# A change to a kernel

A Trainium2 kernel in raw Bass. Each change is traced through the code before it is run; then its result is given, and at the end why.

## The inputs

From the reference program:

~~~python
D_MODEL = 1024
BATCH = 1
SEQ = 1024
DEPTH = 1
MLA_HEADS = 8
QK_NOPE = 64
QK_ROPE = 32
V_HEAD = 64
Q_LORA = 256
KV_LORA = 128
ROPE_THETA = 10000.0
Q_BLOCK = 128
MLA_WIDTH = MLA_HEADS * V_HEAD
RWKV_HEADS = 8
RWKV_HEAD = 64
RWKV_WIDTH = RWKV_HEADS * RWKV_HEAD
DECAY_LORA = 64
A_LORA = 64
GATE_LORA = 128
GN_EPS = 64e-5
N_BRANCHES = 2
MIX_WIDTH = MLA_WIDTH + RWKV_WIDTH
FFN_HIDDEN = 2816
CONV_WIDTH = 3
NORM_EPS = 1e-6
MLA_COLS = Q_LORA + KV_LORA + QK_ROPE
RWKV_COLS = 3 * RWKV_WIDTH + A_LORA + 2 * DECAY_LORA + 2 * GATE_LORA
GATE_COLS = N_BRANCHES * D_MODEL
IN_COLS = MLA_COLS + RWKV_COLS + GATE_COLS
GLA_HEADS = 4
GLA_DK = 64
GLA_DV = 128
GLA_QK_WIDTH = GLA_HEADS * GLA_DK
GLA_WIDTH = GLA_HEADS * GLA_DV
GATE_RANK = 16
GATE_NORMALIZER = 16.0
CHUNK = 64
CONV_WIDTH_2 = D_MODEL // 2
CONV_GROUPS = 8
CONV_K = 3
MIX_WIDTH_2 = GLA_WIDTH + CONV_WIDTH_2
D_FF = int(math.ceil(8 * D_MODEL / 3 / 256) * 256)
COL_Q = GLA_QK_WIDTH
COL_K = GLA_QK_WIDTH
def setup_inputs(seed=0):
    out = dict(first_inputs(seed))
    for name, value in second_inputs(seed + 1).items():
        if name != "x":
            out[name + "_2"] = value
    return out
def setup_inputs(seed=0):
    import zlib
    import numpy as np
    out = dict(_drawn_inputs(seed))
    spreads = {}
    factors = {'q_a_norm_g': 8.0,
     'kv_a_norm_g': 8.0,
     'qn_norm_g': 8.0,
     'qr_norm_g': 8.0,
     'kn_norm_g': 8.0,
     'kr_norm_g': 8.0,
     'w2': 57.617,
     'ln_x_b': 14.53,
     'ffn_conv_b': 4.086,
     'b_gate_2': 8.0,
     'gla_norm_g_2': 24.45,
     'norm2_g_2': 5.06,
     'norm_f_g_2': 8.028,
     'a0': 6.959,
     'k_k': 5.621,
     'k_a': 5.123,
     'ln_x_g': 5.934,
     'norm_ffn_g': 2.739}
    for name, (base, spread) in spreads.items():
        noise = np.random.default_rng([zlib.crc32(name.encode()), seed]).standard_normal(out[name].shape)
        drawn = base * np.exp(spread * noise) if base else spread * noise
        out[name] = __import__('jax').numpy.asarray(drawn.astype(out[name].dtype))
    for name, factor in factors.items():
        out[name] = (out[name] * factor).astype(out[name].dtype)
    return out
~~~

## The kernel

This version passes the check below. Parts that the changes do not touch are left out, as marked.

~~~python
from contextlib import ExitStack
import math
import numpy as np
import concourse.bass as bass
from concourse import mybir
F32 = mybir.dt.float32
FR = mybir.dt.float32r
I32 = mybir.dt.int32
ACT = mybir.ActivationFunctionType
ALU = mybir.AluOpType
AX = mybir.AxisListType
P = 128
# ... lines 13 to 54 left out
        self.sems, self.value, self.frees, self.place, self.before, self.ends = {}, {}, {}, {}, {}, {}
# ... lines 56 to 65 left out
    def at(self, name, *key):
        if self.counting:
            return None, 1
        name, key = self.same.get((name, key), (name, key))
        return self.sems[name], self.value[name, key]
# ... lines 71 to 75 left out
    def dma(self, name, *key):
        return self.mark(name, key, 16)
# ... lines 78 to 98 left out
    def wait_ge(self, sem, value):
        if sem is not None and self.seen.get(id(sem), 0) < value:
            self.seen[id(sem)] = value
            self.e.wait_ge(sem, value)
    def sig(self, name, *key, frees=None):
        self.now = (name, key)
        if frees is not None and self.plan.counting:
            self.plan.frees.setdefault(frees, []).append(self.now)
        return self.plan.mark(name, key, 1)
# ... lines 108 to 162 left out
def v3(ap, k):
    return ap.rearrange("p (a b) -> p a b", a=k)
# ... lines 165 to 168 left out
def program(nc, a, out):
    ctx = ExitStack()
    with ctx:
        plan = Plan(nc, ctx)
        at, end, dma = plan.at, plan.end, plan.dma
        def region(st, name, n, dt=F32):
            return st.enter_context(nc.sbuf_tensor(name, [P, n], dt))[:, :]
        X, W, W1 = region(ctx, "X", 8192), region(ctx, "W", 4096), region(ctx, "W1", 2052)
        CS = region(ctx, "CS", len(CONST) * P + len(HALF) * 64 + 18)
        PC = region(ctx, "PC", sum(n for _, n in PCOLS))
        SM, OTB = region(ctx, "SM", 1024), region(ctx, "OTB", 512)
        room = ExitStack()
        HT, AR, EX = [region(room, n, w) for n, w in (("HT", 8192), ("AR", 22528), ("EX", 4096))]
# ... lines 182 to 195 left out
        ps = ctx.enter_context(nc.psum_tensor("ps", [P, 8, 512], F32))
        cst = {n: CS[:, i * P:(i + 1) * P] for i, n in enumerate(CONST)}
# ... lines 198 to 212 left out
        HT3, HH3, HL3 = v3(HT, 8), v3(HH, 8), v3(HL, 8)
# ... lines 214 to 222 left out
        GST = [W1[:, 512 * i:512 * i + 512] for i in range(4)]
        def take(pe, *key, n=1, banks=BANKS):
            b = plan.next_place(banks, key, n)[1]
            for tok in plan.releases(key):
                pe.wait_ge(*tok)
            return b
        def bank(*key):
            return plan.place.get(key, BANKS[0])[1]
# ... lines 231 to 242 left out
        def mm(pe, o, l, r, start, stop, lax=False):
            if lax:
                return pe.e.matmul(o, l, r, start=start, stop=stop, skip_group_check=True)
            return pe.e.matmul(o, l, r, start=start, stop=stop)
        def tr(pe, o, i):
            return pe.e.transpose(o, i, ident)
        def cp(e, o, x):
            return e.e.activation(o, x, ACT.Copy)
        def tt(e, o, x, y, op):
            return e.e.tensor_tensor(o, x, y, op)
        def ts(e, o, x, s1, s2, o1, o2):
            if s2 is None:
                return e.e.tensor_scalar(o, x, s1, None, o1)
            return e.e.tensor_scalar(o, x, s1, s2, o1, o2)
# ... lines 257 to 275 left out
        def norm1_pe(pe):
            pe.wait_ge(*at("dma_cst", "all"))
            for t in range(NT):
                for h in range(2):
                    b = take(pe, "norm1", t, h)
                    pe.wait_ge(*at("ve_norm1", "xs", t))
                    for j in range(4):
                        i = tr(pe, ps[:, b, j * P:(j + 1) * P], TN[t % 2][:, (4 * h + j) * P:(4 * h + j + 1) * P])
                    i.then_inc(*pe.sig("pe_norm1", t, h))
        def norm1_ve(ve):
            ve.wait_ge(*at("dma_cst", "all"))
            for t in range(NT):
                ss, xs = sm(t, 1), TN[t % 2]
                ve.wait_ge(*at("ae_norm1", "sq", t))
                ts(ve, ss, ss, 1.0 / D, EPS, ALU.mult, ALU.add).then_inc(*ve.sig("ve_norm1", "ms", t))
                ve.wait_ge(*at("ae_norm1", "rms", t))
                ve.e.reciprocal(ss, ss).then_inc(*ve.sig("ve_norm1", "rs", t))
                ve.wait_ge(*at("ve_norm1", "rs", t))
                ts(ve, xs, xt(t), ss, None, ALU.mult, None).then_inc(*ve.sig("ve_norm1", "xs", t))
# ... lines 295 to 353 left out
        def mla_pe(pe):
# ... lines 355 to 362 left out
            for t in range(NT):
                b = take(pe, "mct", t)
                pe.wait_ge(*at("ve_mla", "mcn", 2))
                for j in range(3):
                    x = tr(pe, ps[:, b, j * P:(j + 1) * P], MC3[:, t, j * P:(j + 1) * P])
# ... lines 368 to 380 left out
            for h in range(8):
                s = h % 2
                for n in range(2):
                    for g in range(2):
# ... lines 385 to 388 left out
                        for j in range(4):
                            t = 4 * g + j
                            x = tr(pe, ps[0:96, b, j * P:(j + 1) * P], K96[s][:, t, :] if n else Q4[:, t, h, :])
# ... lines 392 to 407 left out
        def mla_ve(ve):
# ... lines 409 to 411 left out
            for i, (lo, hi) in enumerate(MPARTS):
                red(ve, SSM[:, i, :], SQM3[:, :, lo:hi]).then_inc(*ve.sig("ve_mla", "ss", i))
            for i, (lo, hi) in enumerate(MPARTS):
                ve.wait_ge(*at("ve_mla", "ss", i))
                ts(ve, SSM[:, i, :], SSM[:, i, :], 1.0 / (hi - lo), EPS, ALU.mult,
                   ALU.add).then_inc(*ve.sig("ve_mla", "ms", i))
            ve.wait_ge(*at("ae_mla", "rms"))
            ve.e.reciprocal(sm(16, 24), sm(16, 24)).then_inc(*ve.sig("ve_mla", "rs"))
            ve.wait_ge(*at("ve_mla", "rs"))
            for i, (lo, hi) in enumerate(MPARTS):
                tt(ve, MC3[:, :, lo:hi], MC3[:, :, lo:hi], bl(SSM[:, i, :], hi - lo),
                   ALU.mult).then_inc(*ve.sig("ve_mla", "mcn", i))
            for t in range(NT):
# ... lines 425 to 428 left out
                ts(ve, CKT[:, t * P:(t + 1) * P], ps[:, b, 256:384], pc["g_kva"], None, ALU.mult,
# ... lines 430 to 445 left out
            for i, w in enumerate((64, 32, 64)):
                z = sm(64 + 64 * i, 64)
                ts(ve, z, z, 1.0 / w, EPS, ALU.mult, ALU.add).then_inc(*ve.sig("ve_mla", "hms", i))
# ... lines 449 to 466 left out
            for h in range(8):
                for n, dst in enumerate((HQT[h % 2], HKT[h % 2])):
# ... lines 469 to 474 left out
        def angles_ve(ve):
# ... lines 476 to 483 left out
            ts(ve, TMP, ANG, 1.0 / (2 * math.pi), magic, ALU.mult, ALU.add).then_inc(*ve.sig("ve_mla", "turns", 0))
            ve.wait_ge(*at("ve_mla", "turns", 0))
            ts(ve, TMP, TMP, -magic, None, ALU.add, None).then_inc(*ve.sig("ve_mla", "turns", 1))
            ve.wait_ge(*at("ve_mla", "turns", 1))
            for i, c in enumerate((c1, c2, 2 * math.pi - c1 - c2)):
                stt(ve, ANG, TMP, -c, ANG, ALU.mult, ALU.add).then_inc(*ve.sig("ve_mla", "ang", 1 + i))
                ve.wait_ge(*at("ve_mla", "ang", 1 + i))
            ts(ve, ANG, ANG, lim, -lim, ALU.min, ALU.max).then_inc(*ve.sig("ve_mla", "ang", "sin"))
# ... lines 492 to 494 left out
            ts(ve, TMP, TMP, -1.0, math.pi / 2, ALU.mult, ALU.add).then_inc(*ve.sig("ve_mla", "ang", "cos"))
        def mla_ae(ae):
            for t in range(NT):
                ae.wait_ge(*at("pe_mla", "mc", t))
                cp(ae, MC3[:, t, :], ps[:, bank("mc", t), 0:416]).then_inc(*ae.sig("ae_mla", "mc", t, frees=("mc", t)))
# ... lines 500 to 506 left out
            for t in range(NT):
                for hh in range(2):
                    ae.wait_ge(*at("pe_mla", "q", t, hh))
                    cp(ae, Q3[:, t, hh * 384:(hh + 1) * 384], ps[:, bank("q", t, hh), 0:384]).then_inc(
# ... lines 511 to 521 left out
            for h in range(8):
                for n, dst in enumerate((HQT[h % 2], HKT[h % 2])):
# ... lines 524 to 526 left out
                    cp(ae, dst[:, 512:1024], ps[0:96, bank("hT", h, n, 1), :]).then_inc(
# ... lines 528 to 543 left out
        def mla_sp(sp):
            gates_sp(sp, 0, 14)
            for h in range(8):
                for n, src in enumerate((HQT[h % 2], HKT[h % 2])):
# ... lines 548 to 565 left out
        def shift_pe(pe):
            mla_over(pe)
            for ft in range(16):
# ... lines 569 to 578 left out
                if 1 <= ft < 13:
                    for g in range(2):
                        b = take(pe, "uT", ft - 1, g)
                        pe.wait_ge(*at("ve_rw", "u", ft - 1))
                        for j in range(4):
                            x = tr(pe, ps[:, b, j * P:(j + 1) * P], U2[(ft - 1) % 2][:, (4 * g + j) * P:(4 * g + j + 1) * P])
                        x.then_inc(*pe.sig("pe_rw", "uT", ft - 1, g))
        def shift_ae(ae):
            mla_over(ae)
            for ft in range(16):
# ... lines 589 to 591 left out
                for h in range(2):
                    ae.wait_ge(*at("pe_rw", "proj", ft, h))
                    cp(ae, RAW[s][0:n, 1 + 512 * h:513 + 512 * h], ps[0:n, bank("rw", ft, h), :]).then_inc(
# ... lines 595 to 599 left out
                if 1 <= ft < 13:
                    for g in range(2):
                        ae.wait_ge(*at("pe_rw", "uT", ft - 1, g))
                        cp(ae, U3[:, 4 * g:4 * g + 4, (ft - 1) * P:ft * P], v3(ps[:, bank("uT", ft - 1, g), :], 4)).then_inc(
# ... lines 604 to 609 left out
        def shift_ve(ve):
# ... lines 611 to 613 left out
            ts(ve, C0, C0, -1.0, 1.0, ALU.mult, ALU.add).then_inc(*ve.sig("ve_rw", "c0"))
# ... lines 615 to 629 left out
        def shift_sp(sp):
            mla_over(sp)
            for i, (dst, src) in enumerate(((KKB, a["k_k"][0:1, :]), (KAB, a["k_a"][0:1, :]), (RKB, a["r_k"][0:1, :]),
# ... lines 633 to 639 left out
        rw_d, o_d, oa_d, g_d = a["rw_d"], a["o_d"], a["oa_d"], a["g_d"]
# ... lines 641 to 647 left out
        def prep_pe(pe):
            gates_pe(pe, 14, 16)
            pe.wait_ge(*at("dma_rows", "all"))
            for t in range(NT):
# ... lines 652 to 658 left out
                for d, sg in enumerate((sgf, sgb)):
# ... lines 660 to 677 left out
        def prep_ve(ve):
# ... lines 679 to 691 left out
            ts(ve, RN, RN, 1e-12, None, ALU.max, None).then_inc(*ve.sig("ve_rw", "rnmax"))
# ... lines 693 to 695 left out
            ts(ve, RN, RN, -1.0, None, ALU.mult, None).then_inc(*ve.sig("ve_rw", "rnneg"))
# ... lines 697 to 737 left out
            ve.close("prep", "ve")
        def prep_ge(ge):
            gates_ge(ge, 14, 16)
            for t in range(NT):
                aa, k2, kkn, bb, sgf, sgb, tm = WB[t % 2]
                ge.wait_ge(*at("ve_rw", "bb", t))
                ge.wait_ge(*at("ve_rw", "k2", t))
                ge.wait_ge(*at("ae_rw", "sig", t, "b"))
                for j, src in enumerate((U3[:, t, 0:512], k2, U3[:, t, 1024:1536], kkn, bb, sgf, sgb)):
                    x = ge.e.dma_start(rw_d[t, j], src)
                    if j < 6:
                        x.then_inc(*dma(f"dma_st{t % 2}", t, j))
                    else:
                        x.then_inc(*dma(f"dma_st{t % 2}", t))
                gates_ge(ge, 16 + 2 * t, 18 + 2 * t)
        def prep_sp(sp):
            gates_sp(sp, 14, 32)
        def prep_over(e):
            for g in ("pe", "ve", "ae"):
                e.wait_ge(*end("prep", g))
            e.wait_ge(*at("dma_st0", 6))
            e.wait_ge(*at("dma_st1", 7))
            for i in range(4):
                e.wait_ge(*at(f"dma_gst{i}", 28 + i))
        AQT = [HT[0:96, 2048 * i:2048 * i + 1024] for i in range(2)]
# ... lines 763 to 775 stand in the diff
                    yield
# ... lines 777 to 784 stand in the diff
        def att_sp(sp):
            def load(h):
                x = h % 2
# ... lines 788 to 801 stand in the diff
                    x = mm(pe, ps[:, b + j, :], AQT[h % 2][:, q * P:(q + 1) * P], AKT[h % 2][:, j * 512:(j + 1) * 512],
                           True, True)
                x.then_inc(*pe.sig("pe_att", "sc", i))
# ... lines 805 to 828 stand in the diff
                m, nb = sm(256 + i % 4, 1), sm(264 + i % 4, 1)
                b = bank("sc", i)
                ve.wait_ge(*at("pe_att", "sc", i))
# ... lines 832 to 858 stand in the diff
                ae.wait_ge(*at("ve_att", "nmax", i))
                if i >= 2:
                    ae.wait_ge(*at("pe_att", "pT", i - 2, 1))
                ae.e.activation(APB[i % 2], ps[:, b:b + 2, :].rearrange("p a b -> p (a b)"), ACT.Exp,
                                bias=sm(264 + i % 4, 1), scale=SCALE,
                                accum_out=sm(272 + i % 4, 1)).then_inc(*ae.sig("ae_att", "p", i, frees=("sc", i)))
# ... lines 865 to 882 stand in the diff
        ROWS = slice(0, 64), slice(64, 128)
        def scan_memory(d):
            left = [[r, 0] for r in ([AR[:, 0:14336], EX], [X, AR[:, 16384:22528], W])[d]]
            def part(n):
                for x in left:
                    if x[0].shape[1] - x[1] >= n:
                        x[1] += n
                        return x[0][:, x[1] - n:x[1]]
                raise RuntimeError("no room")
            def heads(n):
                return part(n).rearrange("p (h n) -> p h n", h=4)
            def pair(n):
                return part(512 if n == 2 else 256 * n).rearrange("p (a h n) -> p a h n", a=n, h=4)
            c = Scan()
            c.M4 = part(2048).rearrange("p (h c n) -> p h c n", h=4, c=4)
            c.ART = part(1024).rearrange("p (q c n) -> p q c n", q=4, c=2)
            c.BT, c.KT = v3(part(512), 4), v3(part(512), 4)
            c.E = [part(512) for _ in range(3)]
            c.Rt, c.Kt, c.Bt, c.At = c.E[0], c.E[1], part(512), part(512)
            c.r, c.k2, c.kkn, c.bb, c.sg = [part(512) for _ in range(5)]
            c.vb = [part(512) for _ in range(2)]
            c.An, c.G1, c.G2 = [heads(256) for _ in range(3)]
            c.D1, c.D2, c.D4 = [pair(2) for _ in range(3)]
            c.D8, c.XA, c.XB = [heads(256) for _ in range(3)]
# ... lines 907 to 913 stand in the diff
            c.dN, c.dT, c.g1, c.g2 = [cst[n] for n in (("DL", "DU", "G1L", "G2L") if d == 0 else ("DU", "DL", "G1U", "G2U"))]
            return c
        SC = [scan_memory(d) for d in range(2)]
        MU, VR = sm(620, 128), sm(748, 128)
        def tile_of(d, i):
            return i if d == 0 else 7 - i
        def hv(b, n=512):
            return v3(ps[:, b, 0:n], 4)
        def two(b):
            return ps[:, b, :].rearrange("p (a h n) -> p a h n", a=2, h=4)
        def by_parity(b):
            return ps[:, b:b + 2, 0:P].rearrange("p j (q n) -> p j q n", q=2)
        def even_odd(ap):
            return ap.rearrange("p (q j) n -> p j q n", j=2)
        STEPS = 13
        def scan_sp(sp, d):
            c = SC[d]
            def load(i):
                t = tile_of(d, i)
                for dst, j in ((c.sg, 5 + d), (c.r, 0), (c.k2, 1), (c.kkn, 3)):
                    sp.e.dma_start(dst, rw_d[t, j]).then_inc(*dma(f"dma_ld{d}", i, j))
                sp.e.dma_start(c.bb, rw_d[t, 4]).then_inc(*dma(f"dma_ld{d}", i))
                if i >= 2:
                    sp.wait_ge(*at(f"pe_s{d}", "S", i - 2, 1))
                sp.e.dma_start(c.vb[i % 2], rw_d[t, 2]).then_inc(*dma(f"dma_v{d}{i % 2}", i))
            for i in range(8):
# ... lines 940 to 952 left out
                sp.e.dma_start(o_d[d, tile_of(d, i)], c.OB).then_inc(*dma(f"dma_o{d}", i))
        def scan_pe(pe, d):
            c, PEs, VEs, AEs, GEs = SC[d], f"pe_s{d}", f"ve_s{d}", f"ae_s{d}", f"ge_s{d}"
            src, dst = ROWS[d], ROWS[1 - d]
            def diag(b, c0, lhs, rhs):
                for h in range(4):
                    for js in ROWS:
                        x = mm(pe, ps[js, b, c0 + 64 * h:c0 + 64 * h + 64], lhs[js, h, :], rhs[js, h, :], True, True)
                return x
            def kinds(i, u, q):
                p = 2 * u + q
                bs = [take(pe, PEs, "M", i, u, 2 * q + j) for j in range(2)]
                for c0, lhs in ((0, c.BT), (256, c.KT)):
                    for j, rows in enumerate(ROWS):
# ... lines 967 to 970 left out
            for i in range(8):
# ... lines 972 to 976 left out
                for n, x_ in enumerate((c.At, c.Rt, c.Bt, c.Kt)):
# ... lines 978 to 982 left out
                    for p in range(4):
                        x = tr(pe, ps[:, b, p * P:(p + 1) * P], x_[:, p * P:(p + 1) * P])
                    x.then_inc(*pe.sig(PEs, "T", i, n))
                yield
                for u in range(2):
                    b = take(pe, PEs, "An", i, u, n=2)
                    pe.wait_ge(*at(VEs, "T", i, 2))
                    for q in range(2):
                        p = 2 * u + q
                        for js in ROWS:
                            for n in range(2):
                                for j, rows in enumerate(ROWS):
# ... lines 995 to 1030 left out
                    for h in range(4):
                        for js in ROWS:
# ... lines 1033 to 1079 left out
                    for h in range(4):
                        for js in ROWS:
# ... lines 1082 to 1094 left out
                    for q in range(2):
                        z = slice(64 * q, 64 * q + 64)
                        for n in range(2):
                            for j, rows in enumerate(ROWS):
# ... lines 1099 to 1104 left out
        def state(pe, c, b, u, kind):
            for q in range(2):
                for j, rows in enumerate(ROWS):
                    mm(pe, ps[:, b + j, 64 * q:64 * q + 64], c.ART[rows, 2 * u + q, kind, :], c.SS[rows, 2 * u + q, :],
                       q == 0, False, lax=True)
        def rows_by(pe, b, h, lhs, rhs, last):
            for js in ROWS:
                x = mm(pe, ps[js, b + h % 2, 64 * (h // 2):64 * (h // 2) + 64], lhs[:, js], rhs, False, last, lax=True)
            return x
        def scan_ve(ve, d):
            c, PEs, VEs, AEs, GEs = SC[d], f"pe_s{d}", f"ve_s{d}", f"ae_s{d}", f"ge_s{d}"
            src, dst = ROWS[d], ROWS[1 - d]
# ... lines 1117 to 1124 left out
            for i in range(8):
# ... lines 1126 to 1141 left out
                for u in range(2):
                    b = bank(PEs, "An", i, u)
                    ve.wait_ge(*at(PEs, "An", i, u))
                    for n, mask in enumerate((c.dN, c.dT)):
# ... lines 1146 to 1182 left out
                    st, g = c.SS[:, 2 * u:2 * u + 2, :], G4[:, d, i, 2 * u:2 * u + 2]
# ... lines 1184 to 1189 left out
                o3 = v3(c.OB, 8)
# ... lines 1191 to 1193 left out
                ts(ve, mu, mu, 1.0 / 64, None, ALU.mult, None).then_inc(*ve.sig(VEs, "mu", i))
# ... lines 1195 to 1198 left out
        def scan_ae(ae, d):
            c, PEs, VEs, AEs, GEs = SC[d], f"pe_s{d}", f"ve_s{d}", f"ae_s{d}", f"ge_s{d}"
            src, dst = ROWS[d], ROWS[1 - d]
            def copy(o, x, nm, i, u):
                ae.wait_ge(*at(PEs, nm, i, u))
                cp(ae, o, x).then_inc(*ae.sig(AEs, nm, i, u, frees=(PEs, nm, i, u)))
            for i in range(8):
# ... lines 1206 to 1212 left out
                cp(ae, c.ART[:, :, 1, :], hv(bank(PEs, "T", i, 1))).then_inc(*ae.sig(AEs, "T", i, 1, frees=(PEs, "T", i, 1)))
                ae.wait_ge(*at(PEs, "T", i, 3))
                cp(ae, c.KT, hv(bank(PEs, "T", i, 3))).then_inc(*ae.sig(AEs, "T", i, 3, frees=(PEs, "T", i, 3)))
                yield
                for u in range(2):
# ... lines 1218 to 1242 left out
                    copy(even_odd(v3(c.OB[:, u * 256:(u + 1) * 256], 4)), by_parity(bank(PEs, "O", i, u)), "O", i, u)
                    yield
        def scan_ge(ge, d):
            c, PEs, VEs, AEs, GEs = SC[d], f"pe_s{d}", f"ve_s{d}", f"ae_s{d}", f"ge_s{d}"
            ge.e.memset(c.SS, 0.0).then_inc(*ge.sig(GEs, "S0"))
            for i in range(8):
# ... lines 1249 to 1263 left out
                ge.wait_ge(*at(VEs, "om", i))
                tt(ge, v3(c.E[2], 8), v3(c.OB, 8), v3(c.OB, 8), ALU.mult).then_inc(*ge.sig(GEs, "o2", i))
        LG, LB_ = W1[:, 0:512], W1[:, 512:1024]
        G2 = [W1[:, 1024:1536], W1[:, 1536:2048]]
        GT = [HT[:, 4096 + 512 * i:4608 + 512 * i] for i in range(4)]
        WO = [HT[:, 6144 + 512 * i:6656 + 512 * i] for i in range(4)]
        OAT3 = v3(HT[:, 0:4096], 4)
        OF = [X[:, 0:4096], X[:, 4096:8192]]
        VV = AR[:, 0:4096]
        SQT = AR[:, 6144:10240]
        OBT3 = v3(AR[:, 10240:14336], 4)
        GS = [UL[2], UL[3]]
        TY = [W1[:, 512 * i:512 * i + 512] for i in range(4)]
        def mix(k, n):
            o = AR[:, 16384 + 1024 * k:17408 + 1024 * k] if k < 6 else EX[:, 1024 * (k - 6):1024 * (k - 5)]
            return o[:, n]
        def half(h):
            return slice(512 * h, 512 * h + 512)
        def outa_sp(sp):
            def load(n):
                if n >= 4:
                    sp.wait_ge(*at("pe_mix", "a", 2 * (n - 4) + 1))
                sp.e.dma_start(WO[n % 4], a["w_o"][n][:, 0:512]).then_inc(*dma(f"dma_wo{n % 4}", n))
            def gate(i):
                if i >= 4:
                    sp.wait_ge(*at("ve_mix", "a", i - 4))
# ... lines 1290 to 1296 stand in the diff
            sp.e.dma_start(G2[0], a["g2"][0:128, :]).then_inc(*dma("dma_ln", 2))
            sp.e.dma_start(G2[1], a["g2"][128:256, :]).then_inc(*dma("dma_ln", "all"))
            for n in range(3):
                load(n)
            for i in range(3):
                gate(i)
            yield
            for n in range(8):
                if n + 3 < 8:
                    load(n + 3)
                for h in range(2):
                    if 2 * n + h + 3 < 16:
                        gate(2 * n + h + 3)
                    yield
        def outa_pe(pe):
            yield
            for n in range(8):
                w3 = v3(WO[n % 4], 4)
                for h in range(2):
                    b = take(pe, "outa", n, h)
                    pe.wait_ge(*at(f"dma_wo{n % 4}", n))
                    pe.wait_ge(*at("dma_oat", 0))
                    for k in range(4):
                        x = mm(pe, ps[:, b, :], w3[:, k, :], OAT3[:, k, half(h)], k == 0, k == 3)
                    x.then_inc(*pe.sig("pe_mix", "a", 2 * n + h))
# ... lines 1322 to 1360 left out
        def gn_pe(pe):
            for t in range(NT):
# ... lines 1363 to 1369 left out
                for p in range(4):
                    x = tr(pe, ps[:, b, p * P:(p + 1) * P], SQT[:, 512 + 512 * (t % 2) + p * P:640 + 512 * (t % 2) + p * P])
# ... lines 1372 to 1399 left out
        def var_ve(ve):
            ts(ve, VR, VR, 1.0 / 64, GN_EPS, ALU.mult, ALU.add).then_inc(*ve.sig("ve_mix", "var0"))
# ... lines 1402 to 1406 left out
        def gn_ae(ae):
            for t in range(NT):
                yield
                ae.wait_ge(*at("pe_mix", "gT", t))
                cp(ae, OBT3[:, :, t * P:(t + 1) * P], v3(ps[:, bank("gnT", t), :], 4)).then_inc(
# ... lines 1412 to 1424 left out
        def outb_sp(sp):
# ... lines 1426 to 1429 left out
            for h in range(2):
                for n in range(8):
                    if n >= 4:
                        sp.wait_ge(*at("ve_mix", "ty", h, n - 4))
                    elif h:
# ... lines 1435 to 1465 left out
        def outb_ae(ae):
            for h in range(2):
                for n in range(8):
                    ae.wait_ge(*at("ve_mix", "sum", h, n))
                    cp(ae, HL3[:, n, half(h)], mix(n, half(h))).then_inc(*ae.sig("ae_mix", "hi", h, n))
# ... lines 1471 to 1504 left out
            def take(self):
                if self.made == self.used:
                    self.one()
                self.used += 1
                return self.used - 1
# ... lines 1510 to 1516 left out
        def split_ae(ae):
            def one(i):
# ... lines 1519 to 1523 left out
                cp(ae, whi(i), wtile("split", i)[:, 0:todo[i][1]]).then_inc(*ae.sig("ae_split", i))
# ... lines 1525 to 1531 left out
        def split_pe(pe):
            return Split(skip)
        NTMP = [W1[:, 0:1024], W1[:, 1024:2048]]
        NTT = v3(OTB, 4)
        def norm_pe(pe, nm, banks):
            def half_(t, h):
                b = take(pe, nm, t, h, banks=banks)
                pe.wait_ge(*at("ve_" + nm, "xs", t))
                for j in range(4):
                    x = tr(pe, ps[:, b, j * P:(j + 1) * P], NTMP[t % 2][:, (4 * h + j) * P:(4 * h + j + 1) * P])
                x.then_inc(*pe.sig("pe_" + nm, t, h))
            return lambda bk: norm_steps(bk, skip, half_)
        def norm_ve(ve, nm, gain, over):
            def rows(t):
                ss = sm(t, 1)
                ve.wait_ge(*at("ae_" + nm, "sq", t))
                ts(ve, ss, ss, 1.0 / D, EPS, ALU.mult, ALU.add).then_inc(*ve.sig("ve_" + nm, "ms", t))
                ve.wait_ge(*at("ae_" + nm, "rms", t))
                ve.e.reciprocal(ss, ss).then_inc(*ve.sig("ve_" + nm, "rs", t))
                ve.wait_ge(*at("ve_" + nm, "rs", t))
                ts(ve, NTMP[t % 2], xt(t), ss, None, ALU.mult, None).then_inc(*ve.sig("ve_" + nm, "xs", t))
            def half_(t, h):
# ... lines 1554 to 1563 left out
            return lambda bk: norm_steps(bk, rows, half_)
        def norm_ae(ae, nm, row_ready, over):
# ... lines 1566 to 1575 left out
            def half_(t, h):
                ae.wait_ge(*at("ve_" + nm, "t", t, h))
                cp(ae, HH3[:, 4 * h:4 * h + 4, t * P:(t + 1) * P], NTT).then_inc(*ae.sig("ae_" + nm, "hi", t, h))
            return lambda bk: norm_steps(bk, rows, half_)
# ... lines 1580 to 1582 left out
        def feat_pe(pe, sp, nm, key, h_ready, ncol=P, step=8, banks=BANKS):
            i = sp.next()
            wh, wl = v3(whi(i), 8), v3(wlo(i), 8)
            for h in range(2):
# ... lines 1587 to 1590 left out
                for k in range(8):
# ... lines 1592 to 1596 left out
                    elif k == 7:
# ... lines 1598 to 1601 left out
        def tok_pe(pe, sp, bk, nm, nk, ncols, ah3, al3, a_ready, evac, from_norm=False):
            for tg in range(2):
                if from_norm:
                    bk.need(tg)
                for nh in range(ncols):
                    bs = [take(pe, nm, tg * 4 + j, nh, banks=MAIN) for j in range(4)]
                    for q in range(nk // 2):
# ... lines 1609 to 1612 left out
                        for kk in range(2):
                            k = 2 * q + kk
                            for j in range(4):
# ... lines 1616 to 1624 left out
                                elif k == nk - 1:
# ... lines 1626 to 1629 left out
        def tok_steps(sp, bk, nk, ncols, evac, from_norm=False):
# ... lines 1631 to 1656 left out
        RAWF = [W1[:, 0:1026], W1[:, 1026:2052]]
        def ffn_pe(pe, sp, bk, f_, h_ready, then):
# ... lines 1659 to 1661 left out
            for h in range(2):
                bk.need(h)
                for x, i in enumerate(ws):
# ... lines 1665 to 1669 left out
                    for k in range(8):
# ... lines 1671 to 1675 left out
                        elif k == 7:
# ... lines 1677 to 1681 left out
            for f in range(NF):
# ... lines 1683 to 1686 left out
                if f == 11:
                    down_pe(pe, sp, bk, nm, 0, 12, sa, skip)
# ... lines 1689 to 1692 left out
        def down_pe(pe, sp, bk, nm, f0, nf, sa, evac):
            for tg in range(2):
                for nh in range(2):
                    bs = [take(pe, nm + "d", f0, tg * 4 + j, nh, banks=MAIN) for j in range(4)]
                    for q in range(nf // 2):
# ... lines 1698 to 1701 left out
                        for kk in range(2):
# ... lines 1703 to 1705 left out
                            for j in range(4):
# ... lines 1707 to 1719 left out
                                elif k == nf - 1:
# ... lines 1721 to 1724 left out
        def down_steps(sp, bk, nf, part, evac):
            for tg in range(2):
                for nh in range(2):
                    for q in range(nf // 2):
                        sp.take()
                        for kk in range(2):
                            part(tg, nh, 2 * q + kk)
# ... lines 1732 to 1752 left out
        def ffn_ae(ae, sp, bk, f_, then, start_label):
# ... lines 1754 to 1759 left out
            for f in range(NF):
# ... lines 1761 to 1764 left out
                if conv:
                    for h in range(2):
# ... lines 1767 to 1769 left out
                        cp(ae, RAWF[s][:, 1 + 512 * h:513 + 512 * h], ps[:, bank(nm, f, 0, h), :]).then_inc(
# ... lines 1771 to 1780 left out
                if f == 11:
                    down_ae(ae, sp, bk, nm, ha, sa, 0, 12, skip)
# ... lines 1783 to 1786 left out
        def down_ae(ae, sp, bk, nm, ha, sa, f0, nf, evac):
            def part(tg, nh, k):
                kk = k % 2
                was = before_sa(f0, nf, tg, nh, k)
                ae.wait_ge(*at("ve_" + nm, "up", f0 + nf - 1, 1))
                if was:
                    ae.wait_ge(*at("pe_" + nm, "sa", *was))
                cp(ae, sa[:, kk * 1024:kk * 1024 + 512], ha[:, k, tg * 512:tg * 512 + 512]).then_inc(
                    *ae.sig("ae_" + nm, "sa", f0, tg, nh, k))
            down_steps(sp, bk, nf, part, evac)
        def ffn_ve(ve, sp, bk, f_, then, start_label):
# ... lines 1798 to 1803 left out
            if conv:
                for i, x in enumerate(RAWF):
# ... lines 1806 to 1808 left out
            for f in range(NF):
# ... lines 1810 to 1817 left out
                if conv:
                    ve.wait_ge(*at("ae_" + nm, "raw", f, 1))
                    ts(ve, dst, raw[:, 1:1025], pc["cw1"][:, f:f + 1], pc["cb"][:, f:f + 1], ALU.mult,
# ... lines 1821 to 1849 left out
        def down_ve(ve, sp, bk, nm, ha, sa, f0, nf, ready):
            def part(tg, nh, k):
                kk = k % 2
                ah, al = sa[:, kk * 1024:kk * 1024 + 512], sa[:, kk * 1024 + 512:kk * 1024 + 1024]
                ve.wait_ge(*at("ae_" + nm, "sa", f0, tg, nh, k))
                tt(ve, al, ha[:, k, tg * 512:tg * 512 + 512], ah.bitcast(F32), ALU.subtract).then_inc(
                    *ve.sig("ve_" + nm, "sa", f0, tg, nh, k))
# ... lines 1857 to 1862 left out
            down_steps(sp, bk, nf, part, evac)
# ... lines 1864 to 1876 left out
        UC, CC = W1[:, 0:1026], W1[:, 1026:2050]
# ... lines 1878 to 1890 left out
        def proj2_ae(ae, sp, bk):
            def evac(t, nh):
# ... lines 1893 to 1895 left out
                if nh < 2:
                    cp(ae, (QK3, V23)[nh][:, t, :], ps[:, bank("tok2", t, nh), :]).then_inc(
# ... lines 1898 to 1969 left out
        def conv_ae(ae, sp):
            def after(j, n):
                if n == 0:
                    for h in range(2):
# ... lines 1974 to 1976 left out
                        cp(ae, CC[:, half(h)], ps[:, bank("cv", j, 0, h), :]).then_inc(
                            *ae.sig("ae_cv", j, h, frees=("cv", j, 0, h)))
            return conv_steps(sp, after)
        def conv_ve(ve, sp):
# ... lines 1981 to 1984 left out
            def after(j, n):
                dst = OC3[:, j, :]
                if n == 1:
# ... lines 1988 to 1997 left out
                    ts(ve, dst, UC[:, 2:1026], pc["gw2"][:, j:j + 1], None, ALU.mult, None).then_inc(*ve.sig("ve_cv", "c2", j))
# ... lines 1999 to 2009 left out
        def gla_pe(pe):
            for t in range(NT):
# ... lines 2012 to 2024 left out
                for q in range(2):
                    tr(pe, ps[:, b, q * P:(q + 1) * P], qi[:, q * P:(q + 1) * P])
                for q in range(2):
                    x = tr(pe, ps[:, b, (2 + q) * P:(3 + q) * P], ki[:, q * P:(q + 1) * P])
# ... lines 2029 to 2045 left out
                for c in range(2):
                    if c:
                        pe.wait_ge(*at("ve_gla", "SG", t, 0, 1))
                    elif t:
# ... lines 2050 to 2066 left out
        def gla_ae(ae):
            x_over(ae)
            for t in range(NT):
# ... lines 2070 to 2085 left out
                cp(ae, QKT, ps[:, bank("gT", t), :]).then_inc(*ae.sig("ae_gla", "T", t, frees=("gT", t)))
# ... lines 2087 to 2094 left out
                cp(ae, og, ps[:, bank("gO", t), :]).then_inc(*ae.sig("ae_gla", "O", t, frees=("gO", t)))
# ... lines 2096 to 2101 left out
        def gla_ve(ve):
            x_over(ve)
            ve.e.memset(SG, 0.0).then_inc(*ve.sig("ve_gla", "SG0"))
            for t in range(NT):
# ... lines 2106 to 2129 left out
                for c in range(2):
# ... lines 2131 to 2133 left out
                    elif t:
# ... lines 2135 to 2150 left out
                og, rs = QK3[:, t, :], RS2[:, 4 * t:4 * t + 4]
                ve.wait_ge(*at("ae_gla", "sq", t))
                red(ve, rs, ST3).then_inc(*ve.sig("ve_gla", "ss", t))
                ve.wait_ge(*at("ve_gla", "ss", t))
                ts(ve, rs, rs, 1.0 / 128, EPS, ALU.mult, ALU.add).then_inc(*ve.sig("ve_gla", "ms", t))
                ve.wait_ge(*at("ae_gla", "rms", t))
                ve.e.reciprocal(rs, rs).then_inc(*ve.sig("ve_gla", "rs", t))
                ve.wait_ge(*at("ve_gla", "rs", t))
                tt(ve, v3(og, 4), v3(og, 4), bl(rs, 128), ALU.mult).then_inc(*ve.sig("ve_gla", "on", t))
# ... lines 2160 to 2166 left out
        def cat_pe(pe):
            for t in range(NT):
                b = take(pe, "ogT", t)
                pe.wait_ge(*at("ve_gla", "og", t))
                for p in range(4):
                    x = tr(pe, ps[:, b, p * P:(p + 1) * P], QK3[:, t, p * P:(p + 1) * P])
                x.then_inc(*pe.sig("pe_cat", t))
        def cat_ae(ae):
            gla_over(ae)
            for h in range(2):
                for t in range(4 * h, 4 * h + 4):
                    ae.wait_ge(*at("pe_cat", t))
                    cp(ae, HH3[:, 0:4, t * P:(t + 1) * P], v3(ps[:, bank("ogT", t), :], 4)).then_inc(*ae.sig("ae_cat", t))
                cp(ae, HH3[:, 4:8, half(h)], OC3[:, :, half(h)]).then_inc(*ae.sig("ae_cat", "c", h))
# ... lines 2181 to 2195 left out
        NFB = W1[:, 1024:2048]
# ... lines 2197 to 2204 left out
        def last_ae(ae):
            def rows(t, x):
                if x == 0:
# ... lines 2208 to 2212 left out
                    ae.e.activation(W1[:, 0:1024], xt(t), ACT.Square, accum_out=ss).then_inc(*ae.sig("ae_last", "sq", t))
# ... lines 2214 to 2216 left out
        def last_ve(ve):
            def rows(t, x):
                ss = sm(940 + t, 1)
                if x == 0:
                    ve.wait_ge(*at("ae_last", "sq", t))
                    ts(ve, ss, ss, 1.0 / D, EPS, ALU.mult, ALU.add).then_inc(*ve.sig("ve_last", "ms", t))
                    ve.wait_ge(*at("ae_last", "rms", t))
                    ve.e.reciprocal(ss, ss).then_inc(*ve.sig("ve_last", "rs", t))
                else:
                    ve.wait_ge(*at("ve_last", "rs", t))
# ... lines 2227 to 2239 left out
        def tensor_program(pe):
# ... lines 2241 to 2265 left out
            ffn_pe(pe, sp, bk, "2", lambda h: normed("n2", h), skip)
# ... lines 2267 to 2380 left out
def kernel(**inputs):
# ... lines 2382 to 2427 left out
    a["oa_d"] = nc.dram_tensor("oa_d", [512, 1024], F32, kind="Internal").ap()
# ... lines 2429 to 2431 left out
    a["g_d"] = nc.dram_tensor("g_d", [16, 2, P, 512], F32, kind="Internal").ap()
    a["rw_d"] = nc.dram_tensor("rw_d", [8, 7, P, 512], F32, kind="Internal").ap()
    a["o_d"] = nc.dram_tensor("o_d", [2, 8, P, 512], F32, kind="Internal").ap()
# ... lines 2435 to 2438 left out
~~~

## The check

Each version is built for the chip and then run in the instruction-level simulator with its race detector on. The run must end, and the outputs must be finite and agree with the reference within bounds. A version can fail by a data race, a semaphore race, a deadlock, NaN or inf, wrong values, a read of memory that it has not written, or a refusal by the build. The simulator fills memory that was never written with NaN and refuses most reads of bytes that still belong to an earlier tile.

## Change 1, to the kernel above

~~~diff
--- before.py
+++ after.py
@@ -763,13 +763,16 @@
         AKT = [HT[0:96, 2048 * i + 1024:2048 * i + 2048] for i in range(2)]
         AVH = [v3(HT[:, 4096 + 512 * i:4608 + 512 * i], 8) for i in range(2)]
         APB = [HT[:, 5120 + 1024 * i:6144 + 1024 * i] for i in range(2)]
-        AOP, AOP3 = HT[:, 7168:8192], v3(HT[:, 7168:8192], 8)
-        APT = [W1[:, 1024 * i:1024 * (i + 1)] for i in range(2)]
+        AOT = [OTB, HT[:, 7168:7680]]
+        def apt(i):
+            return (W1[:, 0:1024], W1[:, 1024:2048], SC[0].spare, SC[1].spare)[i % 4]
+        def head_tile(i):
+            return i // 8, i % 8 // 2 + 4 * (i % 2)
         def att_steps(scores, transp, pv, load):
             load(0)
             yield
             for i in range(66):
-                if i % 8 == 2 and i // 8 + 1 < 8:
+                if i % 8 == 4 and i // 8 + 1 < 8:
                     load(i // 8 + 1)
                 if i < 64:
                     scores(i)
@@ -777,8 +780,8 @@
                 if 1 <= i <= 64:
                     transp(i - 1)
                     yield
-                if i >= 2:
-                    pv(i - 2)
+                if i % 2 and i >= 3:
+                    pv((i - 3) // 2)
                     yield
         def skip(*_):
             pass
@@ -788,14 +791,14 @@
                 if h == 0:
                     prep_over(sp)
                 if h >= 2:
-                    sp.wait_ge(*at("pe_att", "pv", 8 * (h - 2) + 7))
+                    sp.wait_ge(*at("pe_att", "pv", 4 * (h - 2) + 3))
                 sp.e.dma_start(AQT[x], a["qk_d"][h, 0]).then_inc(*dma(f"dma_head{x}", h, "q"))
                 sp.e.dma_start(AKT[x], a["qk_d"][h, 1]).then_inc(*dma(f"dma_head{x}", h, "k"))
                 sp.e.dma_start(AVH[x], a["v_d"][h].rearrange("p (t n) -> p t n", t=8)).then_inc(*dma(f"dma_head{x}", h))
             return att_steps(skip, skip, skip, load)
         def att_pe(pe):
             def scores(i):
-                h, q = divmod(i, 8)
+                h, q = head_tile(i)
                 b = take(pe, "sc", i, n=2)
                 pe.wait_ge(*at(f"dma_head{h % 2}", h))
                 for j in range(2):
@@ -805,24 +808,18 @@
             def transp(i):
                 for g in range(2):
                     b = take(pe, "pT", i, g)
-                    pe.wait_ge(*at("ae_att", "p", i))
+                    pe.wait_ge(*at("ve_att", "p", i))
                     for j in range(4):
                         x = tr(pe, ps[:, b, j * P:(j + 1) * P], APB[i % 2][:, (4 * g + j) * P:(4 * g + j + 1) * P])
                     x.then_inc(*pe.sig("pe_att", "pT", i, g))
-            def pv(i):
-                h, q = divmod(i, 8)
-                b = take(pe, "pv", i)
-                pe.wait_ge(*at("ae_att", "pT", i, 1))
+            def pv(m):
+                h = m // 4
+                b = take(pe, "pv", m)
+                pe.wait_ge(*at("ae_att", "pT", 2 * m + 1, 1))
                 for j in range(8):
-                    x = mm(pe, ps[:, b, 0:64], APT[i % 2][:, j * P:(j + 1) * P], AVH[h % 2][:, j, :], j == 0, j == 7)
-                x.then_inc(*pe.sig("pe_att", "pv", i))
-                if i % 16 == 15:
-                    for g in range(2):
-                        b = take(pe, "oT", i, g)
-                        pe.wait_ge(*at("ve_att", "o", i))
-                        for j in range(4):
-                            x = tr(pe, ps[:, b, j * P:(j + 1) * P], AOP[:, (4 * g + j) * P:(4 * g + j + 1) * P])
-                        x.then_inc(*pe.sig("pe_att", "oT", i, g))
+                    for y, cols_ in enumerate(ROWS):
+                        x = mm(pe, ps[cols_, b, 0:P], AVH[h % 2][:, j, :], apt(2 * m + y)[:, j * P:(j + 1) * P], j == 0, j == 7)
+                x.then_inc(*pe.sig("pe_att", "pv", m))
             return att_steps(scores, transp, pv, skip)
         def att_ve(ve):
             def scores(i):
@@ -832,27 +829,13 @@
                 red(ve, m, ps[:, b:b + 2, :].rearrange("p a b -> p (a b)"), ALU.max).then_inc(*ve.sig("ve_att", "max", i))
                 ve.wait_ge(*at("ve_att", "max", i))
                 ts(ve, nb, m, -SCALE, None, ALU.mult, None).then_inc(*ve.sig("ve_att", "nmax", i))
-            def pv(i):
-                h, q = divmod(i, 8)
+            def transp(i):
                 rs = sm(272 + i % 4, 1)
                 ve.wait_ge(*at("ae_att", "p", i))
                 ve.e.reciprocal(rs, rs).then_inc(*ve.sig("ve_att", "inv", i))
                 ve.wait_ge(*at("ve_att", "inv", i))
-                ve.wait_ge(*at("pe_att", "pv", i))
-                if i >= 16:
-                    ve.wait_ge(*at("pe_att", "oT", 16 * (i // 16) - 1, 1))
-                ts(ve, AOP3[:, q, (h % 2) * 64:(h % 2) * 64 + 64], ps[:, bank("pv", i), 0:64], rs, None, ALU.mult,
-                   None).then_inc(*ve.sig("ve_att", "o", i, frees=("pv", i)))
-                if i % 16 == 15:
-                    for g in range(2):
-                        ve.wait_ge(*at("pe_att", "oT", i, g))
-                        if g:
-                            ve.wait_ge(*at("dma_oa", i, 0))
-                        elif i > 16:
-                            ve.wait_ge(*at("dma_oa", i - 16, 1))
-                        ve.e.tensor_copy(OTB, ps[:, bank("oT", i, g), :]).then_inc(
-                            *ve.sig("ve_att", "oT", i, g, frees=("oT", i, g)))
-            return att_steps(scores, skip, pv, skip)
+                ts(ve, APB[i % 2], APB[i % 2], rs, None, ALU.mult, None).then_inc(*ve.sig("ve_att", "p", i))
+            return att_steps(scores, transp, skip, skip)
         def att_ae(ae):
             def scores(i):
                 b = bank("sc", i)
@@ -865,18 +848,26 @@
             def transp(i):
                 for g in range(2):
                     ae.wait_ge(*at("pe_att", "pT", i, g))
-                    if i >= 2:
-                        ae.wait_ge(*at("pe_att", "pv", i - 2))
-                    cp(ae, APT[i % 2][:, 512 * g:512 * g + 512], ps[:, bank("pT", i, g), :]).then_inc(
+                    if i >= 4:
+                        ae.wait_ge(*at("pe_att", "pv", i // 2 - 2))
+                    cp(ae, apt(i)[:, 512 * g:512 * g + 512], ps[:, bank("pT", i, g), :]).then_inc(
                         *ae.sig("ae_att", "pT", i, g, frees=("pT", i, g)))
-            return att_steps(scores, transp, skip, skip)
+            def pv(m):
+                h, q = divmod(m, 4)
+                ae.wait_ge(*at("pe_att", "pv", m))
+                if h >= 2:
+                    ae.wait_ge(*at("dma_oa", h - 2, 1))
+                cp(ae, AOT[h % 2][:, q * P:(q + 1) * P], ps[:, bank("pv", m), 0:P]).then_inc(
+                    *ae.sig("ae_att", "o", m, frees=("pv", m)))
+            return att_steps(scores, transp, pv, skip)
         def att_ge(ge):
-            def pv(i):
-                if i % 16 == 15:
-                    pr = i // 16
-                    for g in range(2):
-                        ge.wait_ge(*at("ve_att", "oT", i, g))
-                        ge.e.dma_start(oa_d[pr * P:(pr + 1) * P, 512 * g:512 * g + 512], OTB).then_inc(*dma("dma_oa", i, g))
+            def pv(m):
+                if m % 4 == 3:
+                    h = m // 4
+                    ge.wait_ge(*at("ae_att", "o", m))
+                    for g, half_ in enumerate(ROWS):
+                        ge.e.dma_start(oa_d[64 * h:64 * h + 64, 512 * g:512 * g + 512], AOT[h % 2][half_, :]).then_inc(
+                            *dma("dma_oa", h, g))
             return att_steps(skip, skip, pv, skip)
         class Scan:
             pass
@@ -907,7 +898,7 @@
             c.X1, c.X2 = pair(3), pair(2)
             c.H2, c.T, c.V2 = [heads(256) for _ in range(3)]
             c.TT, c.Y, c.U = heads(512), heads(256), heads(256)
-            c.SS, c.OB = v3(part(256), 4), part(512)
+            c.SS, c.OB, c.spare = v3(part(256), 4), part(512), part(1024)
             c.TC = cst["TCF"] if d == 0 else cst["TCB"]
             first = CONST.index("SU" if d == 0 else "SL") * P
             c.mask2 = CS[:, first:first + 256]
@@ -1290,7 +1281,7 @@
                 sp.e.dma_start(GT[i % 4], g_d[i // 2, i % 2]).then_inc(*dma(f"dma_gt{i % 4}", "a", i))
             for g in ("pe", "ve", "ae"):
                 sp.wait_ge(*end("att", g))
-            sp.wait_ge(*at("dma_oa", 63, 1))
+            sp.wait_ge(*at("dma_oa", 7, 1))
             sp.e.dma_start(OAT3, oa_d.rearrange("(k p) n -> p k n", p=P)).then_inc(*dma("dma_oat", 0))
             sp.e.dma_start(LG, row(a["ln_x_g"])).then_inc(*dma("dma_ln", 0))
             sp.e.dma_start(LB_, row(a["ln_x_b"])).then_inc(*dma("dma_ln", 1))
~~~

### Trace

1. Hunks in order.
- Views: `AOP` goes; `AOT = [OTB, HT[:, 7168:7680]]`; `apt(i)` has four slots: two halves of W1, `SC[0].spare` and `SC[1].spare`. `head_tile` reorders query tiles.
- `att_steps`: `load` moves to `i % 8 == 4`; `pv` runs at odd steps from 3, with m = 0..31.
- `att_sp`: the wait before a head reload becomes `pv` of `4 * (h - 2) + 3`.
- `att_pe`: transposes wait on `ve_att p`; `pv` writes a transposed output to two partition halves of one bank; the `oT` transposes go.
- `att_ve`: normalises `APB` in place; the output scaling and OTB copies go, with their `dma_oa` waits.
- `att_ae`: new wait for `apt`; new `pv` copy into `AOT` with a `dma_oa` wait.
- `att_ge`: two DMAs per head on `dma_oa`.
- `scan_memory`: `spare` of 1024. `outa_sp`: waits for `dma_oa` key (7, 1).

2. Does `spare` fit? For d = 0 the parts through `XB` sum to 13312. `X1` brings 14080, `X2` (512) falls to EX, and `H2` fills AR at 14336. EX then holds X2 512, T, V2 to 1024, TT 1536, Y and U 2048, SS 2304, OB 2816, spare 3840, under 4096. For d = 1, X fills at 8192 after `kkn`; the 6144 part of AR fills with `H2`; W holds the same 3840 of 4096. It fits. `SC` is assigned after `apt` is defined, but `apt` is called only from the attention steps. Reaching the spare's first write needs `dma_head`, which follows `prep_over`.

3. Are all tiles covered, in the right place? i = 0 gives (0, 0), i = 1 gives (0, 4), i = 2 gives (0, 1), i = 7 gives (0, 7). `pv(m)` takes i = 2m and 2m+1, hence tiles q and q+4 with q = m % 4. Its output is `ps[0:64]` for tile q and `ps[64:128]` for tile q+4. The copy goes to columns `q * P`, and the DMAs send rows 0:64 to columns 0:512 and rows 64:128 to columns 512:1024 at `64 * h`. That matches the old layout, where head h sat at `(h % 2) * 64` of pair h // 2. Step 65 issues `pv(31)`, so all 32 run.

4. Do the two interleaved accumulation groups in one bank destroy each other? Operands are [128, 64] and [128, 128], giving [64, 128] at start partition 0 or 64. The Trainium skill's PSUM page makes a first matmul clear only the quadrants it writes, and groups in different quadrants of one bank independent. Quadrants 0-1 and 2-3 are disjoint, so the sums hold.

5. Is the in-place normalisation ordered? The vector engine waits on `ae_att p`, forms the reciprocal, waits on `inv`, then scales `APB[i % 2]` and signals `p`, on which the transposes wait. The next write of that slot waits for `pe_att pT` of i - 2, which follows the scaling. For `sm(272 + i % 4)`, the accumulator write of i + 4 follows `nmax` of i + 4, a later value of the counter that `p` of i raised. Both close.

6. Is `apt` reused too early? At i = 4 the slot last held i = 0, read by `pv(0)`; the wait is `pv(4 // 2 - 2)` = `pv(0)`. At i = 5, also `pv(0)`, and at i = 63, `pv(29)`, which reads 58 and 59. Slot 63 % 4 = 3 last held 59. Closed.

7. Do the engines wait in a cycle? `transp(k)` runs at step k + 1 and needs `pv(k // 2 - 2)`, issued at step 2(k // 2) - 1, at most k - 1. `load(n)` at step 8(n - 1) + 4 needs `pv(4(n - 2) + 3)`, issued at step 8(n - 1) + 1. The printed attention waits point backwards. The bank placement code is left out.

8. What guards `AOT`? Removed was `ve.wait_ge(*at("dma_oa", i, 0))` before the second copy into OTB, and the wait on (i - 16, 1) before the first. Since each copy waited for the preceding DMA, only one `dma_oa` DMA was in flight at a time. Now there are two buffers and one semaphore `dma_oa`, with 16 per DMA in the order (0,0), (0,1), (1,0), (1,1), ...

The guard is `if h >= 2: ae.wait_ge(*at("dma_oa", h - 2, 1))`. At h = 2, m = 8, the value is 32, meant as head 0's two DMAs. What else may already have incremented it? Head 0's DMAs follow `o` of m = 3 and head 1's follow `o` of m = 7. Before m = 7, ScalarE has waited on no `dma_oa` value at all, because h is 0 or 1. `att_ge` waits only for `ae_att o`. So head 1's DMAs can be issued with head 0's still in flight, and `o` of m = 7 comes before the wait at m = 8.

Total in flight is then up to 64 increments, and any 32 meet the wait: for example 30 from head 0 and 2 from head 1.

9. Does queue order on GpSimd save it? The DMA page of the Trainium skill has a DMA's 16 increments coming from engines that finish independently, and names this case: with two DMAs sharing one semaphore, the wait for the earlier can pass on the later's increments. Issue from one queue does not order completion across engines.

The same holds at h = 3 (value 64, head 2's DMAs possibly in flight) through h = 7 (value 192, head 6's possibly in flight). The consequence would be ScalarE overwriting OTB while a DMA of head 0 still reads it. By contrast `dma_head{x}`, `dma_st{t % 2}` and `dma_v{d}{i % 2}` split by slot.

10. Remaining places. Sharing by g = 0 and g = 1 of one head is harmless in itself, as only the later total is awaited. The final wait on (7, 1) is 16 × 16 = 256, the whole count, so the load of `OAT3` is sound. LG and the other loads into W1 follow the ends of the three attention engines.

11. Weighing: layout, space, PSUM halves and the attention waits hold. The standing fault is the wait on `dma_oa` of h - 2, which head h - 1's DMAs can meet. It exists in the ordering whatever the timing, so a race detector should flag it as a semaphore race, first at head 2. The `AOT` overwrite is the data race behind it, and depends on that wait passing early. The forecast is a semaphore race.

Verdict before the run: it fails with a semaphore race (chance of passing: 8 in 100).

### Result

The version failed with a semaphore race.

~~~text
SemaphoreRace: Activation (I-25908) waits for semaphore $174 dma_oa >= 32, which can be met by Pool (I-28819) (incremented it to 16), Pool (I-28820) (incremented it to 32) and also by Pool (I-28851) (incremented it to 48), Pool (I-28852) (incremented it to 64): on hardware the wait may pass after either.
~~~

## Trying a fix

Step 8 found it: Activation's `dma_oa` >= 32 is the head 2 wait; Pool I-28819 and I-28820 (16, 32) are head 0's DMAs, I-28851 and I-28852 (48, 64) head 1's. The repair gives each `AOT` buffer its own semaphore and makes `outa_sp` await both.

~~~diff
--- before.py
+++ after.py
@@ -857,5 +857,5 @@
                 ae.wait_ge(*at("pe_att", "pv", m))
                 if h >= 2:
-                    ae.wait_ge(*at("dma_oa", h - 2, 1))
+                    ae.wait_ge(*at(f"dma_oa{h % 2}", h - 2, 1))
                 cp(ae, AOT[h % 2][:, q * P:(q + 1) * P], ps[:, bank("pv", m), 0:P]).then_inc(
                     *ae.sig("ae_att", "o", m, frees=("pv", m)))
@@ -868,5 +868,5 @@
                     for g, half_ in enumerate(ROWS):
                         ge.e.dma_start(oa_d[64 * h:64 * h + 64, 512 * g:512 * g + 512], AOT[h % 2][half_, :]).then_inc(
-                            *dma("dma_oa", h, g))
+                            *dma(f"dma_oa{h % 2}", h, g))
             return att_steps(skip, skip, pv, skip)
         class Scan:
@@ -1282,5 +1282,6 @@
             for g in ("pe", "ve", "ae"):
                 sp.wait_ge(*end("att", g))
-            sp.wait_ge(*at("dma_oa", 7, 1))
+            sp.wait_ge(*at("dma_oa0", 6, 1))
+            sp.wait_ge(*at("dma_oa1", 7, 1))
             sp.e.dma_start(OAT3, oa_d.rearrange("(k p) n -> p k n", p=P)).then_inc(*dma("dma_oat", 0))
             sp.e.dma_start(LG, row(a["ln_x_g"])).then_inc(*dma("dma_ln", 0))
~~~

Head h's DMAs follow `o` of its last m, hence ScalarE's wait for head h - 2 on the same semaphore; no uncounted increment can meet it. Each semaphore ends at 8 × 16 = 128, and `outa_sp` awaits both before loading `OAT3` or `WO`. One more semaphore name likely fits. The remaining risk is a fault hidden until now, in the use of `spare` beside left-out lines or the two-half accumulation. Chance of passing: 84 in 100.

The patched version passed the check.

The pass confirms that one count per `AOT` buffer removes the race in the simulator; the patched version was not run on a chip. The patch cures the fault: both buffers, both DMAs per head and their overlap stay, at the price of one more semaphore. That the extra name fits was a guess at left-out lines, which the build bears out. The two waits in `outa_sp` were not tested apart from the split.

## Why change 1 failed

The rule comes from the message and from the DMA page of the Trainium skill: engines finish independently, so two DMAs in flight on one semaphore can fill each other's count. Before the change, each copy into OTB waited for the preceding DMA out of it, so only one was in flight.

A chip is exposed too: a wait passed early lets ScalarE overwrite OTB while head 0's DMA still reads it. That corruption was not run.

The trace in hindsight. Step 8 decided it, by listing head 1's DMAs beside head 0's as able to meet the same wait. Step 9 closed the queue-order escape with the skill's rule. Step 7 rested partly on left-out bank placement code, and said so. The patched version keeps the layout, PSUM halves, `apt` reuse and `spare` that steps 2 to 7 closed, so its pass settles those doubts for the simulator. The possible `AOT` overwrite named in step 11 goes with the same repair.

To carry over. When a change lets more DMAs be in flight on one semaphore, as a second source buffer does, look at each wait for a count on it. Every increment that the wait does not count must be ordered after the wait or after the increments that it counts; where neither holds, a semaphore for each in-flight slot is a repair.
